# A change to a kernel

A Trainium2 kernel in raw Bass. Each change is traced through the code before it is run; then its result is given, and at the end why.

## The inputs

From the reference program:

~~~python
D_MODEL = 1024
BATCH = 1
SEQ = 512
DEPTH = 2
MEM_LEN = 256
BRANCH_WIDTH = D_MODEL // 2
N_BRANCH = 4
RWKV_HEAD_DIM = 64
RWKV_HEADS = BRANCH_WIDTH // RWKV_HEAD_DIM
RWKV_LORA = 64
RWKV_GN_EPS = 64e-5
MLA_NOPE = 64
MLA_ROPE = 32
MLA_V = 64
MLA_HEADS = BRANCH_WIDTH // MLA_V
MLA_Q_LORA = 3 * D_MODEL // 8
MLA_KV_LORA = D_MODEL // 4
ROPE_THETA = 10000.0
Q_BLOCK = 128
CONV_KERNEL = 31
XATTN_HEADS = 4
XATTN_HEAD_DIM = BRANCH_WIDTH // XATTN_HEADS
DEEPNORM_ALPHA = (2.0 * DEPTH) ** 0.25
DEEPNORM_BETA = (8.0 * DEPTH) ** -0.25
LN_EPS = 1e-5
RMS_EPS = 1e-6
MASK_VALUE = -1e30
RWKV_SHIFT_COLS = 3 * BRANCH_WIDTH + 2 * RWKV_LORA
SPLIT_SIZES = (
    RWKV_SHIFT_COLS, BRANCH_WIDTH,
    MLA_Q_LORA, MLA_KV_LORA, MLA_ROPE, BRANCH_WIDTH,
    2 * BRANCH_WIDTH, BRANCH_WIDTH,
    BRANCH_WIDTH, BRANCH_WIDTH,
    N_BRANCH * D_MODEL,
)
SPLIT_POINTS = tuple(int(s) for s in np.cumsum(SPLIT_SIZES)[:-1])
IN_COLS = int(sum(SPLIT_SIZES))
GRID_W = 64
def setup_inputs(seed=0):
    out = dict(first_inputs(seed))
    for name, value in second_inputs(seed + 1).items():
        if name != "x":
            out[name + "_2"] = value
    return out
def setup_inputs(seed=0):
    import zlib
    import numpy as np
    out = dict(_drawn_inputs(seed))
    spreads = {}
    factors = {'mem': 6.332,
     'b_gate': 8.0,
     'rwkv_w2': 8.0,
     'rwkv_a0': 8.0,
     'rwkv_a2': 2.762,
     'rwkv_k_k': 8.0,
     'rwkv_k_a': 8.0,
     'rwkv_lnx_g': 8.0,
     'rwkv_lnx_b': 8.0,
     'mla_q_norm': 8.0,
     'mla_w_uq': 5.014,
     'mla_kv_norm': 8.0,
     'mla_w_ukv': 3.745,
     'conv_b': 8.0,
     'conv_ln_g': 8.0,
     'conv_ln_b': 8.0,
     'xattn_w_mem_kv': 6.093,
     'ctx_2': 2.781,
     'b_ada_2': 2.886,
     'g_mix_2': 5.601,
     'g_ffn_2': 3.141,
     'q_gain_2': 8.0,
     'k_gain_2': 8.0,
     'pool_scale_2': 6.845}
    for name, (base, spread) in spreads.items():
        noise = np.random.default_rng([zlib.crc32(name.encode()), seed]).standard_normal(out[name].shape)
        drawn = base * np.exp(spread * noise) if base else spread * noise
        out[name] = __import__('jax').numpy.asarray(drawn.astype(out[name].dtype))
    for name, factor in factors.items():
        out[name] = (out[name] * factor).astype(out[name].dtype)
    return out
~~~

## The kernel

This version passes the check below. Parts that the changes do not touch are left out, as marked.

~~~python
from contextlib import ExitStack
import numpy as np
import concourse.bass as bass
from concourse import mybir
from concourse.alu_op_type import AluOpType as ALU
F32 = mybir.dt.float32
I32 = mybir.dt.int32
F32R = mybir.dt.float32r
ACT = mybir.ActivationFunctionType
AX_X = mybir.AxisListType.X
P = 128
T = 512
D = 1024
DK = D // P
W = 512
WT = W // P
NB = 4
# ... lines 18 to 23 left out
TAPS = 31
RW_TILES = 13
# ... lines 26 to 28 left out
RING = 3
PARTS = 2
# ... lines 31 to 39 left out
NPAR = _at
CCOL = {}
# ... lines 42 to 45 left out
    CCOL[_name] = _at
    _at += _n
NCST = _at
# ... lines 49 to 59 left out
    def __init__(self, handles):
        self.handles, self.of = handles, {}
# ... lines 62 to 66 left out
    def __init__(self, W, source, is_split):
        self.ring, self.highs, self.lows, self.arrived, self.used, self.hi_made, self.lo_made = W
        self.source, self.splits = source, is_split
        self.place = {n: s for s, n in enumerate(is_split)}
        self.sent = self.hi_at = self.lo_at = 0
    def send(self, sp, upto):
        for n in range(self.sent, min(upto, NCHUNKS)):
            last = n - RING
            if last in self.place:
                sp.wait_ge(self.lo_made, self.place[last] + 1)
            elif last >= 0:
                sp.wait_ge(self.used, last + 1)
            sp.dma_start(self.ring[:, n % RING, :], self.source(n)).then_inc(self.arrived[n % RING], 16)
        self.sent = max(self.sent, upto)
    def hi(self, nc, act, upto):
        for n in range(self.hi_at, min(upto, NCHUNKS)):
            if n in self.place:
                s = self.place[n]
                self.wait(act, n)
                if s >= PARTS:
                    act.wait_ge(self.used, self.splits[s - PARTS] + 1)
                nc.scalar.activation(self.high(n), self.chunk(n), ACT.Copy).then_inc(self.hi_made, 1)
        self.hi_at = max(self.hi_at, upto)
# ... lines 90 to 97 left out
    def wait_high(self, pe, n):
        pe.wait_ge(self.hi_made, self.place[n] + 1)
    def wait_split(self, pe, n):
        pe.wait_ge(self.lo_made, self.place[n] + 1)
    def chunk(self, n):
        return self.ring[:, n % RING, :]
    def high(self, n):
        return self.highs[:, self.place[n] % PARTS, :]
    def low(self, n):
        return self.lows[:, self.place[n] % PARTS, :]
def with_high(nc, ps, high, xhigh, xlow, start, mark=None):
    mm = nc.tensor.matmul(ps, high, xhigh, start=start, stop=False)
    if mark is not None:
        mm.then_inc(mark, 1)
    nc.tensor.matmul(ps, high, xlow, start=False, stop=False)
def three(nc, ps, high, low, xhigh, xlow, start, stop, mark=None):
    mm = nc.tensor.matmul(ps, high, xhigh, start=start, stop=False)
    if mark is not None:
        mm.then_inc(mark, 1)
    nc.tensor.matmul(ps, high, xlow, start=False, stop=False)
    return nc.tensor.matmul(ps, low, xhigh, start=False, stop=stop)
def tile_of(chunk, k, m=P):
    return chunk[:, k * m:(k + 1) * m]
def build(nc, A):
    with ExitStack() as ctx:
        def sb(name, shape, dt=F32):
            return ctx.enter_context(nc.sbuf_tensor(name, shape, dt))
        pools = [[nc.alloc_semaphore(f"stage{p}_{i}") for i in range(50)] for p in range(2)]
        arrived = [nc.alloc_semaphore(f"chunk_arrived{i}") for i in range(RING)]
        used = nc.alloc_semaphore("chunks_used")
        hi_made, lo_made = nc.alloc_semaphore("high_made"), nc.alloc_semaphore("low_made")
        loaded = nc.alloc_semaphore("loaded")
        stored = nc.alloc_semaphore("stored")
        constants = nc.alloc_semaphore("second_constants")
        PS = ctx.enter_context(nc.psum_tensor("ps", [P, 8, 512], F32))
        turn = [0]
        def stage():
            turn[0] += 1
            return Names(pools[turn[0] % 2]), pools[(turn[0] + 1) % 2]
# ... lines 137 to 139 left out
        XH, XL = sb("x_high", [P, DK, T], F32R)[:, :, :], sb("x_low", [P, DK, T], F32R)[:, :, :]
# ... lines 141 to 145 left out
        stream = Stream(WR, weights, split)
# ... lines 147 to 150 left out
def clear(sp, sems):
    for s in sems:
        sp.sem_clear(s)
class Pair:
    def __init__(self, query, key, value, nkeys, out, group, diagonal=None):
        self.query, self.key, self.value = query, key, value
        self.nkeys, self.out, self.group, self.diagonal = nkeys, out, group, diagonal
        self.blocks = nkeys // P
        per = 3 if self.blocks > 4 else 4
        self.batches = [(u, k, min(per, self.blocks - k)) for u in range(2) for k in range(0, self.blocks, per)]
class Beside:
    def __init__(self, nc, stream, bank, first, high, low, places):
        self.nc, self.stream, self.bank, self.first, self.high, self.low, self.places = nc, stream, bank, first, high, low, places
    def send(self, sp):
        self.stream.send(sp, self.first + len(self.places) + RING - 1)
# ... lines 166 to 169 left out
        stream, n = self.stream, self.first + t
# ... lines 171 to 182 left out
    def scalar(self, act, S, piece):
        t, part = divmod(piece, 3)
        if t >= len(self.places):
            return
        if part == 2:
            act.wait_ge(S("beside"), t + 1)
            self.nc.scalar.activation(self.places[t], self.bank, ACT.Copy).then_inc(S("beside_out"), 1)
        self.stream.hi(self.nc, act, self.first + t + 2)
    def pool(self, pool, piece):
        self.stream.lo(self.nc, pool, self.first + min(piece // 3, len(self.places) - 1) + 2)
def attention(nc, stage, PS, ident, causal, pairs, results, scale, probs, probsT, small, gates=None, opening=None, beside=None):
    S, other = stage()
# ... lines 195 to 222 left out
    with nc.Block() as block:
        @block.sync
        def _(sp):
            if beside is not None:
                beside.send(sp)
            clear(sp, other)
        @block.tensor
        def _(pe):
# ... lines 231 to 239 left out
            def turn(i, late):
                p = pairs[i]
                half = len(p.batches) // 2
                for b in range(half * late, half * late + half):
                    u, kb, n = p.batches[b]
                    pe.wait_ge(S("normed"), 2 * i + u + 1)
                    if first_batch[i] + b >= 2:
                        copier, count = copied[first_batch[i] + b - 2]
# ... lines 248 to 251 left out
            def product(i):
# ... lines 253 to 327 left out
                        nc.gpsimd.tensor_scalar(prob(i, u), prob(i, u), stats[:, 3, n:n + 1], None, ALU.mult).then_inc(S("normed"), 1)
# ... lines 329 to 375 left out
def first(nc, ctx, A, PS, XH, XL, stream, mods, stage, loaded):
    def sb(name, shape, dt=F32):
        return ctx.enter_context(nc.sbuf_tensor(name, shape, dt))
    xh = XH.bitcast(F32)
    used = stream.used
    cst = sb("cst", [P, NCST])
    par = sb("par", [P, NPAR])
    oneless = sb("oneless", [P, 4])
    chunk_decays = sb("chunk_decays", [P, 4 * NCH])
    rope = sb("rope", [P, 2, T])
    BR = sb("BR", [P, NB * WT, T])
    room = ExitStack()
    X = room.enter_context(nc.sbuf_tensor("X", [P, 48 * T], F32))
    def C(name, n=1, k=0):
        a = CCOL[name] + k
        return cst[:, a:a + n]
    def par_col(name, k=0):
        a = PCOL[name] + k
        return par[:, a:a + 1]
# ... lines 395 to 457 stand in the diff
            room = ExitStack()
            X = room.enter_context(nc.sbuf_tensor(f"X{layer}", [P, 48 * T], F32))
        def gemm(pe, bank, n, rhs, done, m=P, base=0, wait_bank=None):
            stream.wait(pe, n)
            for k in range(DK):
                mm = nc.tensor.matmul(PS[base:base + m, bank, 0:rhs.shape[2]], tile_of(stream.chunk(n), k)[:, 0:m],
# ... lines 464 to 475 left out
        n0 = base + FIRST["rwkv"]
# ... lines 477 to 479 left out
        PP = X[:, 26 * T:26 * T + 4 * NCH * 65].rearrange("p (c j t) -> p c j t", c=4, j=NCH)
        PI = XT(31, 4)
        KK, TMP = XT(35, 4), XT(39, 4)
        praw = X[:, 43 * T:43 * T + 2 * 513].rearrange("p (c t) -> p c t", c=2)
        diff = X[:, 43 * T + 2 * 513:45 * T + 2 * 513].rearrange("p (c t) -> p c t", c=2)
# ... lines 485 to 515 stand in the diff
                            nc.tensor.matmul(PS[:, 4 + c, :], C("head_ones", P), TMP[:, c, :], start=True, stop=True).then_inc(S("knorm2"), 1)
                    if i == 10:
                        for c in range(4):
                            pe.wait_ge(S("rkr"), c + 1)
                            pe.wait_ge(S("kfloor"), c + 1)
                            nc.tensor.matmul(PS[:, 4 + c, :], C("head_ones", P), TMP[:, c, :], start=True, stop=True).then_inc(S("bonus_sum"), 1)
# ... lines 522 to 538 left out
            def _(act):
                a = nc.scalar
                def decay(c):
                    act.wait_ge(S("cum"), c + 1)
# ... lines 543 to 549 stand in the diff
                        act.wait_ge(S("zeroed"), 1)
                    if i >= 2:
                        act.wait_ge(S("mixed"), i - 1)
                    a.activation(praw[:, i % 2, 1:T + 1], PS[:, i % 4, :], ACT.Copy).then_inc(S("evicted"), 1)
                    stream.hi(nc, act, n0 + min(i + 3, RW_TILES + 1))
# ... lines 555 to 565 stand in the diff
                    if i == 4:
                        for c in range(4):
                            act.wait_ge(S("kraw"), c + 1)
                            a.activation(TMP[:, c, :], KK[:, c, :], ACT.Square).then_inc(S("ksq"), 1)
# ... lines 570 to 572 left out
                    if i == 6:
                        for c in range(4):
                            act.wait_ge(S("kfloor"), c + 1)
                            a.activation(TMP[:, c, :], TMP[:, c, :], ACT.Ln).then_inc(S("klog"), 1)
                    if i == 7:
                        for c in range(4):
# ... lines 579 to 587 stand in the diff
                v.tensor_scalar(oneless[:, :], par[:, PCOL["k_a"]:PCOL["k_a"] + 4], -1.0, 1.0, ALU.mult, ALU.add).then_inc(S("oneless"), 1)
                for i, t in enumerate(RW_ORDER):
                    dve.wait_ge(S("evicted"), i + 1)
                    v.tensor_tensor(diff[:, i % 2, :], praw[:, i % 2, 0:T], PS[:, i % 4, :], ALU.subtract).then_inc(S("diff"), 1)
                    dve.wait_ge(S("diff"), i + 1)
                    v.scalar_tensor_tensor(out=M[:, t, :], in0=diff[:, i % 2, :], scalar=par_col("mu", t),
                                           in1=PS[:, i % 4, :], op0=ALU.mult, op1=ALU.add).then_inc(S("mixed"), 1)
                    if 1 <= i <= 4:
# ... lines 596 to 606 stand in the diff
                            dve.wait_ge(S("cum"), c + 1)
                            v.tensor_scalar(SG[:, c, :], AA[:, c, :], par_col("k_a", c), oneless[:, c:c + 1], ALU.mult, ALU.add).then_inc(S("kscale"), 1)
                    if i == 4:
# ... lines 610 to 612 left out
                            v.tensor_tensor(M[:, 4 + c, :], M[:, 4 + c, :], SG[:, c, :], ALU.mult).then_inc(S("kmod"), 1)
                    if i == 6:
# ... lines 615 to 620 stand in the diff
                            v.tensor_tensor(KK[:, c, :], KK[:, c, :], SG[:, c, :], ALU.mult).then_inc(S("kk"), 1)
                        for c in range(4):
# ... lines 623 to 642 left out
                for c in range(4):
                    dve.wait_ge(S("bonus_sum"), c + 1)
# ... lines 645 to 650 stand in the diff
        KE, BE = XT(8, 4), XT(26, 4)
        YY = XT(26, 4)
        def heads(i, w=64):
            return X[:, i * T:i * T + 8 * w].rearrange("p (e c t) -> p e c t", e=2, c=4)
        GB, GK = ([X[:, a * T:(a + 2) * T].rearrange("p (h x t) -> p h x t", h=8, x=2) for a in (i, i + 2)] for i in (31, 35))
# ... lines 656 to 709 left out
        S, other = stage()
        with nc.Block() as block:
            @block.sync
            def _(sp):
                clear(sp, other)
# ... lines 715 to 928 left out
        n0 = base + FIRST["mla"]
        QL, QN = XT(4, 5), XT(9, 5)
        SQ, KP, RST = XT(14, 5), XT(19), XT(20, 2)
# ... lines 932 to 934 left out
        S, other = stage()
        with nc.Block() as block:
            @block.sync
            def _(sp):
                stream.send(sp, n0 + 3)
                clear(sp, other)
                stream.send(sp, n0 + 11 + RING - 1)
# ... lines 942 to 960 left out
                    mm = nc.tensor.matmul(PS[:, bank, :], C("ones", P), SQ[:, t, :], start=t in (0, 3), stop=t in (2, 4))
# ... lines 962 to 1080 left out
            def _(pool):
                stream.lo(nc, pool, n0 + 6)
                pool.wait_ge(S("kp_rot"), 1)
                pool.wait_ge(S("rwkv_branch"), 4)
                for h in range(8):
                    nc.gpsimd.tensor_copy(KH[pe_rows, h, :], KPR[pe_rows, :]).then_inc(S("kp_copied"), 1)
                pool.wait_ge(S("kp_copied"), 8)
                stream.lo(nc, pool, n0 + 11 + 1)
# ... lines 1089 to 1099 left out
        SGM, ACC, Y0, SQ, RST = XT(5, 4), XT(9, 4), XT(13, 4), XT(17, 4), XT(21)
# ... lines 1101 to 1104 left out
        S, other = stage()
        with nc.Block() as block:
            @block.sync
            def _(sp):
                sp.dma_start(X[:, 44 * T:48 * T], A["memT"]).then_inc(S("mem"), 16)
                stream.send(sp, ng + RING)
                clear(sp, other)
                stream.send(sp, nm + 8 + RING - 1)
                sp.wait_ge(S("mem"), 16)
# ... lines 1114 to 1127 left out
                    mm = nc.tensor.matmul(PS[:, 0, :], C("ones", P), ACC[:, c, :], start=(c == 0), stop=(c == 3))
# ... lines 1129 to 1133 left out
                    mm = nc.tensor.matmul(PS[:, 1, :], C("ones", P), SQ[:, c, :], start=(c == 0), stop=(c == 3))
# ... lines 1135 to 1182 left out
            def _(dve):
# ... lines 1184 to 1190 left out
                for tap in range(TAPS):
                    for c in range(4):
                        w = par_col("conv_w", c * TAPS + tap)
                        acc = PS[:, c, :]
                        if tap == 0:
                            ins = v.tensor_scalar(acc, H0[:, c, 0:T], w, par_col("conv_b", c), ALU.mult, ALU.add)
                        else:
                            dve.wait_ge(S("tap"), 4 * (tap - 1) + c + 1)
                            ins = v.scalar_tensor_tensor(out=ACC[:, c, :] if tap == TAPS - 1 else acc, in0=H0[:, c, tap:tap + T], scalar=w, in1=acc,
# ... lines 1200 to 1204 left out
                    v.scalar_tensor_tensor(out=Y0[:, c, :], in0=PS[:, 0, :], scalar=-1.0 / W, in1=ACC[:, c, :], op0=ALU.mult, op1=ALU.add).then_inc(S("centred"), 1)
# ... lines 1206 to 1209 left out
                    v.tensor_tensor(Y0[:, c, :], Y0[:, c, :], RST, ALU.mult).then_inc(S("normed"), 1)
            @block.gpsimd
            def _(pool):
                stream.lo(nc, pool, ng + 2)
                for t in range(16):
                    if t < 8:
                        pool.wait_ge(S("silu"), t + 1)
                        nc.gpsimd.tensor_tensor(BR[:, t, :], BR[:, t, :], GNOW[:, t % 4, :], ALU.mult).then_inc(S("gated"), 1)
                    stream.lo(nc, pool, ng + min(t + 3, 16))
                stream.lo(nc, pool, nm + 8 + 1)
# ... lines 1220 to 1226 left out
        attention(nc, stage, PS, ident, None, [memory_pair(p, q) for p in range(2) for q in range(4)],
                  [(BR[:, 12 + 2 * (g // 2):14 + 2 * (g // 2), 256 * (g % 2):256 * (g % 2) + 256], lambda bank: bank.rearrange("p (u t) -> p u t", u=2)) for g in range(4)],
                  128.0 ** -0.5, [XT(0), XT(1), XT(2)], [XT(4), XT(5)], XT(14),
                  [GLATER[:, 4 + 2 * (g // 2):6 + 2 * (g // 2), 256 * (g % 2):256 * (g % 2) + 256] for g in range(4)], gate_conv)
        room.close()
        n0 = base + FIRST["merge"]
        room = ExitStack()
        BL, BH = (room.enter_context(nc.sbuf_tensor(f"branches_{part}{layer}", [P, NB * WT, T], F32R))[:, :, :] for part in ("low", "high"))
        Y = room.enter_context(nc.sbuf_tensor(f"merging{layer}", [P, 18 * T], F32))
        def YT(i, n=1):
            return Y[:, i * T:(i + n) * T] if n == 1 else Y[:, i * T:(i + n) * T].rearrange("p (n t) -> p n t", n=n)
# ... lines 1238 to 1245 left out
        S, other = stage()
        with nc.Block() as block:
# ... lines 1248 to 1303 left out
            def _(dve):
# ... lines 1305 to 1308 left out
                for i in range(32):
# ... lines 1310 to 1320 left out
                        v.tensor_tensor(MG[:, m, :], MG[:, m, :], WEIGHTED[:, n, :], ALU.add).then_inc(S("merged"), 1)
                    if i == 0:
                        dve.wait_ge(S("silu_c"), 1)
                    for t in range(min(48, 48 * i // 30), min(48, 48 * (i + 1) // 30)):
                        dve.wait_ge(S(f"rows{t % 4}"), 16 * (t // 4 + 1))
                        for c in range(2):
                            if 2 * t + c:
                                dve.wait_ge(S("ada"), 2 * t + c)
                            v.tensor_tensor_reduce(PROD, rows_of(t), CB[:, c, :], 1.0, 0.0, ALU.mult, ALU.add, AD[:, t, c:c + 1]).then_inc(S("ada"), 1)
                dve.wait_ge(S("ada"), 96)
                v.tensor_copy(mods[:, layer, :], WEIGHTED[:, 0, 0:96]).then_inc(S("mods"), 1)
            @block.gpsimd
            def _(pool):
                stream.lo(nc, pool, n0 + 48 + 1)
        room.close()
# ... lines 1336 to 1344 stand in the diff
            def _(sp):
                stream.send(sp, n0 + RING)
                clear(sp, other)
                stream.send(sp, n0 + 8 + RING - 1)
            @block.tensor
            def _(pe):
                for t in range(8):
                    if t >= 4:
                        pe.wait_ge(S("residual"), t - 3)
                    if t == 0:
                        stream.wait_high(pe, n0)
                        for k in range(DK):
                            pe.wait_ge(S("merged_low"), k + 1)
                            with_high(nc, PS[:, 0, :], tile_of(stream.high(n0), k), MH[:, k, :], ML[:, k, :], k == 0, used if k == 0 else None)
                        stream.wait_split(pe, n0)
                        for k in range(DK):
                            mm = nc.tensor.matmul(PS[:, 0, :], tile_of(stream.low(n0), k), MH[:, k, :], start=False, stop=(k == DK - 1))
# ... lines 1362 to 1373 stand in the diff
                for k in range(DK):
                    a.activation(MH[:, k, :], MG[:, k, :], ACT.Copy).then_inc(S("merged_high"), 1)
                    if k == 1:
# ... lines 1377 to 1400 stand in the diff
                for k in range(DK):
                    dve.wait_ge(S("merged_high"), k + 1)
                    v.tensor_tensor(ML[:, k, :], MG[:, k, :], MH[:, k, :].bitcast(F32), ALU.subtract).then_inc(S("merged_low"), 1)
                for t in range(8):
                    dve.wait_ge(S("product"), t + 1)
                    v.scalar_tensor_tensor(out=RR[:, t, :], in0=xh[:, t, :], scalar=DEEP_ALPHA, in1=PS[:, t % 4, :], op0=ALU.mult, op1=ALU.add).then_inc(S("residual_high"), 1)
                    dve.wait_ge(S("residual_high"), t + 1)
                    v.scalar_tensor_tensor(out=RR[:, t, :], in0=XL[:, t, :].bitcast(F32), scalar=DEEP_ALPHA, in1=RR[:, t, :], op0=ALU.mult, op1=ALU.add).then_inc(S("residual"), 1)
                    if t:
# ... lines 1410 to 1434 stand in the diff
XB = T + 16
PCOL2 = {}
# ... lines 1437 to 1449 left out
FH = FT // 2
# ... lines 1451 to 1459 left out
def second(nc, ctx, A, PS, XH, XL, stream, mods, stage, constants, stored):
    def sb(name, shape, dt=F32):
        return ctx.enter_context(nc.sbuf_tensor(name, shape, dt))
    cst = sb("cst2", [P, NCST2])
    par = sb("par2", [P, NPAR2])
# ... lines 1465 to 1469 left out
    def C(name, n=1, k=0):
        a = CCOL2[name] + k
        return cst[:, a:a + n]
    def par_col(name, k=0, n=1):
        a = PCOL2[name] + k
        return par[:, a:a + n]
    def tiles_of(X, i, n=1, w=T):
# ... lines 1477 to 1479 left out
    eps = C("eps")
    early = CCOL2["cos"]
    SH1, SC1, GA1, SH2, SC2, GA2 = (8 * i for i in range(6))
    for layer in range(LAYERS):
        update = layer < LAYERS - 1
        base = SECOND + layer * NCHUNK2
        used = stream.used
        room = ExitStack()
        mixed = room.enter_context(nc.sbuf_tensor(f"mixed{layer}", [P, 12 * T], F32))
        lower = ExitStack()
        Y = lower.enter_context(nc.sbuf_tensor(f"tiles{layer}", [P, 32 * T], F32))
        above = ExitStack()
        HC, HCL = (above.enter_context(nc.sbuf_tensor(f"context_{part}{layer}", [P, DK, CTX], F32R))[:, :, :] for part in ("high", "low"))
        def XT(i, n=1, w=T):
            return tiles_of(Y, i, n, w)
# ... lines 1495 to 1522 left out
        class Norm:
            def __init__(self, S, which, shift, sts, scratch, summed=True):
                self.S, self.which, self.shift, self.sts, self.known = S, which, shift, sts, summed
                self.slots = {"x": tiles_of(scratch, 0, 4), "c": tiles_of(scratch, 4, 4 if summed else 8, CTX)}
                self.inverse = {"x": tiles_of(scratch, 6 if summed else 8), "c": tiles_of(scratch, 7 if summed else 9)[:, 0:CTX]}
            def tensor(self, pe, n_first):
                if n_first is not None:
                    nc.tensor.matmul(PS[:, 3, 0:1], C("ones", P), C("ones"), start=True, stop=True).then_inc(used, 1)
# ... lines 1531 to 1538 left out
            def scalar(self, act, upto):
                a, S = nc.scalar, self.S
                def squares(s):
# ... lines 1542 to 1589 left out
            def vector(self, dve):
                S = self.S
                for s in self.sts:
                    nm = s["name"]
                    def normed(t):
                        if t >= 4:
                            dve.wait_ge(S("l" + nm), t - 3)
                        nc.vector.scalar_tensor_tensor(out=self.slots[nm][:, t % 4, :], in0=s["src"][:, t, :], scalar=gain[:, self.which, t, s["k"]:s["k"] + 1],
                                                       in1=self.inverse[nm], op0=ALU.mult, op1=ALU.mult).then_inc(S("normed" + nm), 1)
# ... lines 1599 to 1624 left out
        n0 = base + FIRST2["in"]
# ... lines 1626 to 1645 left out
        S, other = stage()
        norm = Norm(S, 0, SH1, streams, Y[:, 18 * T:28 * T], layer > 0)
# ... lines 1648 to 1775 left out
            def _(pool):
                stream.lo(nc, pool, n0 + 11 + 1)
# ... lines 1778 to 1783 left out
        S, other = stage()
        with nc.Block() as block:
            @block.sync
            def _(sp):
                sp.dma_start(Z[:, 0:8 * T], A["dft"]).then_inc(S("dft"), 16)
                clear(sp, other)
                sp.wait_ge(S("dft"), 16)
# ... lines 1791 to 1794 left out
                def link(ins):
                    done[0] += 1
                    ins.then_inc(S("pool_step"), 1)
                    pool.wait_ge(S("pool_step"), done[0])
# ... lines 1799 to 1887 left out
                def _(sp):
                    stream.send(sp, first + RING)
                    clear(sp, other)
                    stream.send(sp, first + chunks + RING - 1)
# ... lines 1892 to 1945 left out
                        nc.vector.tensor_tensor(low, x, high.bitcast(F32), ALU.subtract).then_inc(S("low" + nm), 1)
# ... lines 1947 to 1959 left out
        with nc.sbuf_tensor(f"mixed_parts{layer}", [P, 24 * T], F32R) as parts:
# ... lines 1961 to 1967 left out
        HC, HCL = (room.enter_context(nc.sbuf_tensor(f"context_again_{part}{layer}", [P, DK, CTX], F32R))[:, :, :] for part in ("high", "low"))
        streams[1].update(h=HC, l=HCL)
        hidden = room.enter_context(nc.sbuf_tensor(f"hidden_parts{layer}", [P, 33 * T], F32R))
        scratch = room.enter_context(nc.sbuf_tensor(f"hidden_scratch{layer}", [P, 8 * T], F32))
# ... lines 1972 to 1981 left out
                def _(sp):
                    stream.send(sp, n0 + RING)
                    clear(sp, other)
                    stream.send(sp, n0 + 2 * FH + RING - 1)
# ... lines 1986 to 2000 left out
                    def high(t):
                        for s in full:
                            act.wait_ge(S("act" + s["name"]), t + 1)
                            nc.scalar.activation(FFN[s["name"]][0][:, t, :], PR[s["name"]][:, t % 2, :], ACT.Copy).then_inc(S("high" + s["name"]), 1)
# ... lines 2005 to 2020 left out
                    def low(t):
                        for s in full:
                            pool.wait_ge(S("high" + s["name"]), t + 1)
                            nc.gpsimd.tensor_tensor(FFN[s["name"]][1][:, t, :], PR[s["name"]][:, t % 2, :], FFN[s["name"]][0][:, t, :].bitcast(F32), ALU.subtract).then_inc(S("low" + s["name"]), 1)
# ... lines 2025 to 2043 left out
    S, other = stage()
    with nc.Block() as block:
        @block.sync
        def _(sp):
            sp.dma_start(A["out"], xT[:, :, :].rearrange("p k t -> p (k t)")).then_inc(stored, 16)
            sp.wait_ge(stored, 16)
# ... lines 2050 to 2126 left out
        low = (t // (2 * n) == s // (2 * n)) & ((t // n) % 2 == 1) & ((s // n) % 2 == 0)
# ... lines 2128 to 2169 left out
        rows = dn[part * FH * P:(part + 1) * FH * P]
# ... lines 2171 to 2197 left out
        lo, hi = np.clip(t - w // 2, 0, n), np.clip(t + w - w // 2, 0, n)
# ... lines 2199 to 2214 left out
    ang = (place[r // 32] * freqs[r % 16][:, None]).astype(np.float32).astype(np.float64)
# ... lines 2216 to 2244 left out
    arrays, A = {}, {}
# ... lines 2246 to 2248 left out
        A[name] = nc.dram_tensor(f"in_{name}", a.shape, mybir.dt.from_np(a.dtype), kind="ExternalInput").ap()
# ... lines 2250 to 2254 left out
~~~

## The check

Each version is built for the chip and then run in the instruction-level simulator with its race detector on. The run must end, and the outputs must be finite and agree with the reference within bounds. A version can fail by a data race, a semaphore race, a deadlock, NaN or inf, wrong values, a read of memory that it has not written, or a refusal by the build. The simulator fills memory that was never written with NaN and refuses most reads of bytes that still belong to an earlier tile.

## Change 1, to the kernel above

~~~diff
--- before.py
+++ after.py
@@ -395,63 +395,112 @@
     def XT(i, n=1, w=T):
         return X[:, i * T:(i + n) * T] if n == 1 else X[:, i * T:i * T + n * w].rearrange("p (n t) -> p n t", n=n)
     ident = C("ident", P)
-    S, other = stage()
-    with nc.Block() as block:
-        @block.sync
-        def _(sp):
+    class Norm1:
+        def __init__(self, S, rst):
+            self.S, self.rst = lambda name: S("ln_" + name), rst
+            self.rows, self.squares, self.run = BR[:, 8:16, :], BR[:, 0:8, :], BR[:, 7, :]
+        def tensor(self, pe):
+            S = self.S
+            nc.tensor.matmul(PS[:, 6, :], C("ones", P), self.run, start=True, stop=True).then_inc(S("sum"), 1)
+            for t in range(8):
+                pe.wait_ge(S("sq"), t + 1)
+                mm = nc.tensor.matmul(PS[:, 7, :], C("ones", P), self.squares[:, t, :], start=(t == 0), stop=(t == 7))
+            mm.then_inc(S("sumsq"), 1)
+        def scalar(self, act):
+            S, a = self.S, nc.scalar
+            for t in range(8):
+                act.wait_ge(S("centred"), t + 1)
+                a.activation(self.squares[:, t, :], self.rows[:, t, :], ACT.Square).then_inc(S("sq"), 1)
+            act.wait_ge(S("sumsq"), 1)
+            a.activation(self.rst, PS[:, 7, :], ACT.Ln, scale=1.0 / D, bias=C("eps", 1, 2)).then_inc(S("log"), 1)
+            act.wait_ge(S("log"), 1)
+            a.activation(self.rst, self.rst, ACT.Exp, scale=-0.5).then_inc(S("rstd"), 1)
+            for t in range(8):
+                act.wait_ge(S("normed"), t + 1)
+                a.activation(self.squares[:, t, :], self.rows[:, t, :], ACT.Identity, scale=par_col("ln_g", t), bias=par_col("ln_b", t)).then_inc(S("x_new"), 1)
+                act.wait_ge(S("x_new"), t + 1)
+                a.activation(XH[:, t, :], self.squares[:, t, :], ACT.Copy).then_inc(S("x_high"), 1)
+        def vector(self, dve):
+            S, v = self.S, nc.vector
+            def normed(t):
+                dve.wait_ge(S("sq"), t + 1)
+                v.tensor_tensor(self.rows[:, t, :], self.rows[:, t, :], self.rst, ALU.mult).then_inc(S("normed"), 1)
+            dve.wait_ge(S("sum"), 1)
+            for t in range(8):
+                v.scalar_tensor_tensor(out=self.rows[:, t, :], in0=PS[:, 6, :], scalar=-1.0 / D, in1=self.rows[:, t, :], op0=ALU.mult, op1=ALU.add).then_inc(S("centred"), 1)
+            dve.wait_ge(S("rstd"), 1)
+            normed(0)
+            normed(1)
+            for t in range(8):
+                dve.wait_ge(S("x_high"), t + 1)
+                v.tensor_tensor(XL[:, t, :], self.squares[:, t, :], xh[:, t, :], ALU.subtract).then_inc(S("x_low"), 1)
+                if t + 2 < 8:
+                    normed(t + 2)
+    class Opening:
+        def __init__(self, S):
+            self.S = lambda name: S("ln_" + name)
+        def sync(self, sp, n0):
+            S = self.S
             for k in range(0, DK, 2):
                 sp.dma_start(X[:, (4 + k) * T:(6 + k) * T], A["xT"][:, k * T:(k + 2) * T]).then_inc(S(f"x_in{k}"), 16)
-                if k == 0:
-                    sp.dma_start(cst[:, :], A["cst1"]).then_inc(loaded, 16)
-                    sp.dma_start(X[64:96, 0:T].bitcast(I32), A["pos"].partition_broadcast(32)).then_inc(loaded, 16)
-            sp.wait_ge(loaded, 32)
-        @block.vector
-        def _(dve):
-            count = [0]
-            def link(ins):
-                count[0] += 1
-                ins.then_inc(S("angle_step"), 1)
-                dve.wait_ge(S("angle_step"), count[0])
-            two_pi = 2.0 * np.pi
-            c1 = float(np.float32(6.28125))
-            c2 = float(np.float32(round((two_pi - c1) * 2 ** 19) / 2 ** 19))
-            c3 = float(np.float32(two_pi - c1 - c2))
-            magic = float(1.5 * 2 ** 23)
-            pos, ang, turns, cosr = (X[64:96, i * T:(i + 1) * T] for i in range(4))
-            rows = slice(64, 96)
-            freq = cst[rows, CCOL["freq"]:CCOL["freq"] + 1]
-            sgn = cst[rows, CCOL["sign"]:CCOL["sign"] + 1]
-            dve.wait_ge(loaded, 32)
-            v = nc.vector
-            link(v.tensor_copy(turns, pos.bitcast(I32)))
-            link(v.tensor_scalar(ang, turns, freq, None, ALU.mult))
-            link(v.tensor_scalar(pos, ang, 1.0 / two_pi, None, ALU.mult))
-            link(v.tensor_scalar(turns, pos, magic, None, ALU.add))
-            link(v.tensor_scalar(turns, turns, magic, None, ALU.subtract))
-            for c in (c1, c2, c3):
-                link(v.scalar_tensor_tensor(out=ang, in0=turns, scalar=-c, in1=ang, op0=ALU.mult, op1=ALU.add))
-            link(v.tensor_scalar(cosr, ang, float(np.pi / 2), None, ALU.add))
-            link(v.tensor_scalar(pos, cosr, float(np.pi), None, ALU.is_gt))
-            link(v.scalar_tensor_tensor(out=cosr, in0=pos, scalar=-two_pi, in1=cosr, op0=ALU.mult, op1=ALU.add))
-            top = float(np.float32(3.1415925))
-            link(v.tensor_scalar(cosr, cosr, top, -top, ALU.min, ALU.max))
-            link(v.tensor_scalar(ang, ang, top, -top, ALU.min, ALU.max))
-            v.memset(oneless[:, :], 0.0).then_inc(S("angles"), 1)
-            dve.wait_ge(S("sines"), 2)
-            v.tensor_scalar(rope[rows, 1, :], rope[rows, 1, :], sgn, None, ALU.mult).then_inc(S("signed"), 1)
-        @block.scalar
-        def _(act):
+                if k < 4:
+                    stream.send(sp, n0 + 1 + k // 2)
+        def constants(self, sp):
+            sp.dma_start(cst[:, :], A["cst1"]).then_inc(loaded, 16)
+            sp.dma_start(rope[64:96, 0, :].bitcast(I32), A["pos"].partition_broadcast(32)).then_inc(loaded, 16)
+        def scalar(self, act, n0):
+            S = self.S
             for k in range(DK):
                 act.wait_ge(S(f"x_in{k // 2 * 2}"), 16)
-                nc.scalar.activation(XH[:, k, :], XT(4 + k), ACT.Copy).then_inc(S("x_hi"), 1)
-            act.wait_ge(S("angles"), 1)
-            nc.scalar.activation(rope[64:96, 0, :], X[64:96, 3 * T:4 * T], ACT.Sin).then_inc(S("sines"), 1)
-            nc.scalar.activation(rope[64:96, 1, :], X[64:96, T:2 * T], ACT.Sin).then_inc(S("sines"), 1)
-        @block.gpsimd
-        def _(pool):
+                nc.scalar.activation(XH[:, k, :], XT(4 + k), ACT.Copy).then_inc(S("x_high"), 1)
+                if k in (1, 3):
+                    stream.hi(nc, act, n0 + 1 + k // 2)
+        def vector(self, dve):
+            S = self.S
             for k in range(DK):
-                pool.wait_ge(S("x_hi"), k + 1)
-                nc.gpsimd.tensor_tensor(XL[:, k, :], XT(4 + k), xh[:, k, :], ALU.subtract).then_inc(S("x_lo"), 1)
+                dve.wait_ge(S("x_high"), k + 1)
+                nc.vector.tensor_tensor(XL[:, k, :], XT(4 + k), xh[:, k, :], ALU.subtract).then_inc(S("x_low"), 1)
+    class Rope:
+        def __init__(self, S):
+            self.S, self.count = lambda name: S("rope_" + name), 0
+            self.ang, self.turns, self.cosr, self.over = (X[64:96, (17 + i) * T:(18 + i) * T] for i in range(4))
+            self.freq = cst[64:96, CCOL["freq"]:CCOL["freq"] + 1]
+            self.sign = cst[64:96, CCOL["sign"]:CCOL["sign"] + 1]
+        def link(self, dve, ins):
+            self.count += 1
+            ins.then_inc(self.S("step"), 1)
+            dve.wait_ge(self.S("step"), self.count)
+        def turns_of(self, dve):
+            v = nc.vector
+            dve.wait_ge(loaded, 32)
+            self.link(dve, v.tensor_copy(self.over, rope[64:96, 0, :].bitcast(I32)))
+            self.link(dve, v.tensor_scalar(self.ang, self.over, self.freq, None, ALU.mult))
+            magic = float(1.5 * 2 ** 23)
+            self.link(dve, v.tensor_scalar(self.over, self.ang, 1.0 / (2.0 * np.pi), None, ALU.mult))
+            self.link(dve, v.tensor_scalar(self.turns, self.over, magic, None, ALU.add))
+            self.link(dve, v.tensor_scalar(self.turns, self.turns, magic, None, ALU.subtract))
+        def reduced(self, dve):
+            v = nc.vector
+            c1 = float(np.float32(6.28125))
+            c2 = float(np.float32(round((2.0 * np.pi - c1) * 2 ** 19) / 2 ** 19))
+            c3 = float(np.float32(2.0 * np.pi - c1 - c2))
+            for c in (c1, c2, c3):
+                self.link(dve, v.scalar_tensor_tensor(out=self.ang, in0=self.turns, scalar=-c, in1=self.ang, op0=ALU.mult, op1=ALU.add))
+        def cosine(self, dve):
+            v = nc.vector
+            self.link(dve, v.tensor_scalar(self.cosr, self.ang, float(np.pi / 2), None, ALU.add))
+            self.link(dve, v.tensor_scalar(self.over, self.cosr, float(np.pi), None, ALU.is_gt))
+            self.link(dve, v.scalar_tensor_tensor(out=self.cosr, in0=self.over, scalar=-2.0 * np.pi, in1=self.cosr, op0=ALU.mult, op1=ALU.add))
+            top = float(np.float32(3.1415925))
+            self.link(dve, v.tensor_scalar(self.cosr, self.cosr, top, -top, ALU.min, ALU.max))
+            v.tensor_scalar(self.ang, self.ang, top, -top, ALU.min, ALU.max).then_inc(self.S("angles"), 1)
+        def sines(self, act):
+            act.wait_ge(self.S("angles"), 1)
+            nc.scalar.activation(rope[64:96, 0, :], self.cosr, ACT.Sin).then_inc(self.S("sines"), 1)
+            nc.scalar.activation(rope[64:96, 1, :], self.ang, ACT.Sin).then_inc(self.S("sines"), 1)
+        def signed(self, dve):
+            dve.wait_ge(self.S("sines"), 2)
+            nc.vector.tensor_scalar(rope[64:96, 1, :], rope[64:96, 1, :], self.sign, None, ALU.mult).then_inc(self.S("signed"), 1)
     for layer in range(LAYERS):
         base = layer * NCHUNK1
         if layer:
@@ -485,31 +534,59 @@
         AR = BR[:, 0:8, :].rearrange("p a t -> p (a t)").rearrange("p (c q x t) -> p c q x t", c=4, q=4, x=2)
         BT, KT = BR[:, 8:12, :], BR[:, 12:16, :]
         S, other = stage()
+        before = Norm1(S, XT(42)) if layer else Opening(S)
+        angles = Rope(S)
         with nc.Block() as block:
             @block.sync
             def _(sp):
-                stream.send(sp, n0 + 1)
-                sp.dma_start(par[:, :], A["par1"][layer, :, :]).then_inc(S("par"), 16)
-                stream.send(sp, n0 + RING)
-                clear(sp, other)
+                if layer == 0:
+                    before.sync(sp, n0)
+                    sp.dma_start(par[:, :], A["par1"][layer, :, :]).then_inc(S("par"), 16)
+                    stream.send(sp, n0 + RING)
+                    before.constants(sp)
+                    clear(sp, other)
+                else:
+                    stream.send(sp, n0 + RING)
+                    clear(sp, other)
+                    sp.wait_ge(before.S("x_new"), 8)
+                    sp.dma_start(par[:, :], A["par1"][layer, :, :]).then_inc(S("par"), 16)
                 stream.send(sp, n0 + RW_TILES + RING - 1)
                 sp.wait_ge(S("par"), 16)
+                if layer == 0:
+                    sp.wait_ge(loaded, 32)
             @block.tensor
             def _(pe):
                 w2a2 = par[:, PCOL["w2a2"]:PCOL["w2a2"] + 512]
-                for i in range(RW_TILES):
+                if layer:
+                    before.tensor(pe)
+                for j in range(2):
+                    stream.wait_high(pe, n0 + j)
+                for k in range(DK):
+                    pe.wait_ge(before.S("x_low"), k + 1)
+                    for j in range(2):
+                        with_high(nc, PS[:, j, :], tile_of(stream.high(n0 + j), k), XH[:, k, :], XL[:, k, :], k == 0, used if j == 0 and k == 0 and n0 else None)
+                for j in range(2):
+                    stream.wait_split(pe, n0 + j)
+                    for k in range(DK):
+                        mm = nc.tensor.matmul(PS[:, j, :], tile_of(stream.low(n0 + j), k), XH[:, k, :], start=False, stop=(k == DK - 1))
+                        if j and k == 0:
+                            mm.then_inc(used, 1)
+                    mm.then_inc(S("product"), 1)
+                for i in range(2, RW_TILES):
                     if i >= 4:
                         pe.wait_ge(S("mixed"), i - 3)
                     gemm3(pe, i % 4, n0 + i, XH, XL, S("product"))
-                    if i == 1:
+                    if i == 2:
                         pe.wait_ge(S("tanh"), 1)
                         for c in range(4):
                             nc.tensor.matmul(PS[:, 4 + c, :], w2a2[0:64, c * P:(c + 1) * P], TH[0:64, :], start=True, stop=True).then_inc(S("lora"), 1)
-                    if i == 2:
+                    if i == 3:
                         for c in range(4):
                             pe.wait_ge(S("gates"), c + 1)
                             nc.tensor.matmul(PS[:, 4 + c, :], w2a2[64:128, c * P:(c + 1) * P], M[64:128, 12, :], start=True, stop=True).then_inc(S("lora"), 1)
                     if i == 5:
+                        if layer == 0:
+                            pe.wait_ge(loaded, 32)
                         pe.wait_ge(S("gates"), 8)
                         for c in range(4):
                             pe.wait_ge(S("ksq"), c + 1)
@@ -543,7 +620,11 @@
                     act.wait_ge(S("first_decay"), 1)
                     a.activation(PP[:, c, :, 1:65], LC[:, c, :].rearrange("p (j t) -> p j t", j=NCH), ACT.Exp, scale=-EXPH).then_inc(S("decays"), 1)
                     a.activation(PI[:, c, :], LC[:, c, :], ACT.Exp, scale=EXPH).then_inc(S("decays"), 1)
-                stream.hi(nc, act, n0 + PARTS)
+                if layer:
+                    stream.hi(nc, act, n0 + PARTS)
+                    before.scalar(act)
+                else:
+                    before.scalar(act, n0)
                 for i in range(RW_TILES):
                     act.wait_ge(S("product"), i + 1)
                     if i == 0:
@@ -555,11 +636,11 @@
                     if i == 0:
                         act.wait_ge(S("mixed"), 1)
                         a.activation(TH[0:64, :], M[0:64, 12, :], ACT.Tanh).then_inc(S("tanh"), 1)
-                    if i == 1:
+                    if i == 2:
                         for c in range(4):
                             act.wait_ge(S("lora"), c + 1)
                             a.activation(SG[:, c, :], PS[:, 4 + c, :], ACT.Sigmoid, bias=par_col("w0", c)).then_inc(S("gates"), 1)
-                    if i == 2:
+                    if i == 3:
                         for c in range(4):
                             act.wait_ge(S("lora"), 4 + c + 1)
                             a.activation(AA[:, c, :], PS[:, 4 + c, :], ACT.Sigmoid, bias=par_col("a0", c)).then_inc(S("gates"), 1)
@@ -579,9 +660,12 @@
                             act.wait_ge(S("klog"), c + 1)
                             act.wait_ge(S("kmod"), c + 1)
                             a.activation(SG[:, c, :], TMP[:, c, :], ACT.Exp, scale=-0.5).then_inc(S("kinv"), 1)
+                    if layer == 0 and i == 11:
+                        angles.sines(act)
             @block.vector
             def _(dve):
                 v = nc.vector
+                before.vector(dve)
                 v.memset(praw[:, :, 0:1], 0.0).then_inc(S("zeroed"), 1)
                 v.memset(PP[:, :, :, 0:1], 1.0).then_inc(S("first_decay"), 1)
                 dve.wait_ge(S("par"), 16)
@@ -596,11 +680,13 @@
                         c = i - 1
                         dve.wait_ge(S("mixed"), i + 1)
                         v.tensor_scalar(KK[:, c, :], M[:, 4 + c, :], par_col("k_k", c), None, ALU.mult).then_inc(S("kraw"), 1)
-                    if i == 2:
+                    if i == 3:
+                        if layer == 0:
+                            dve.wait_ge(loaded, 32)
                         for c in range(4):
                             dve.wait_ge(S("gates"), c + 1)
                             v.tensor_tensor_scan(LC[:, c, :], C("reset", T), SG[:, c, :], 0.0, ALU.mult, ALU.add).then_inc(S("cum"), 1)
-                    if i == 3:
+                    if i == 4:
                         dve.wait_ge(S("oneless"), 1)
                         for c in range(4):
                             dve.wait_ge(S("gates"), 4 + c + 1)
@@ -615,6 +701,13 @@
                         for c in range(4):
                             dve.wait_ge(S("knorm2"), c + 1)
                             v.tensor_scalar(TMP[:, c, :], PS[:, 4 + c, :], 1e-24, None, ALU.max).then_inc(S("kfloor"), 1)
+                    if layer == 0 and i == 7:
+                        dve.wait_ge(S("decays"), 8)
+                        angles.turns_of(dve)
+                    if layer == 0 and i == 8:
+                        angles.reduced(dve)
+                    if layer == 0 and i == 9:
+                        angles.cosine(dve)
                     if i == 8:
                         for c in range(4):
                             dve.wait_ge(S("kinv"), c + 1)
@@ -645,6 +738,8 @@
                     dve.wait_ge(S("done"), 2 * c + 2)
                     dve.wait_ge(S("mixed"), 10 + c)
                     v.tensor_tensor(M[:, c, :], PS[:, 4 + c, :], M[:, 8 + c, :], ALU.mult).then_inc(S("bonus"), 1)
+                if layer == 0:
+                    angles.signed(dve)
         BON = M[:, 0:4, :]
         VF = M[:, 8:12, :]
         TV, TA, TB, TK = XT(4, 4), XT(12, 4), XT(16, 4), XT(20, 4)
@@ -1336,9 +1431,8 @@
         n0 = base + FIRST["out"]
         room = ExitStack()
         MH, ML = (room.enter_context(nc.sbuf_tensor(f"merged_{part}{layer}", [P, DK, T], F32R))[:, :, :] for part in ("high", "low"))
-        RR, SQ = (room.enter_context(nc.sbuf_tensor(name, [P, DK, T], F32))[:, :, :] for name in (f"residuals{layer}", f"residual_squares{layer}"))
-        Y = room.enter_context(nc.sbuf_tensor(f"merged{layer}", [P, 16 * T], F32))
-        RST, RUN = YT(0), YT(1)
+        Y = room.enter_context(nc.sbuf_tensor(f"merged{layer}", [P, 2 * T], F32))
+        RR, RUN = BR[:, 8:16, :], BR[:, 7, :]
         S, other = stage()
         with nc.Block() as block:
             @block.sync
@@ -1362,12 +1456,6 @@
                         mm.then_inc(S("product"), 1)
                     else:
                         gemm3(pe, t % 4, n0 + t, MH, ML, S("product"))
-                pe.wait_ge(S("run"), 7)
-                nc.tensor.matmul(PS[:, 4, :], C("ones", P), RUN, start=True, stop=True).then_inc(S("sum"), 1)
-                for t in range(8):
-                    pe.wait_ge(S("sq"), t + 1)
-                    mm = nc.tensor.matmul(PS[:, 5, :], C("ones", P), SQ[:, t, :], start=(t == 0), stop=(t == 7))
-                mm.then_inc(S("sumsq"), 1)
             @block.scalar
             def _(act):
                 a = nc.scalar
@@ -1377,24 +1465,10 @@
                         stream.hi(nc, act, n0 + 2)
                 for t in range(3, 10):
                     stream.hi(nc, act, n0 + t)
-                a.activation(YT(2)[:, 0:1], C("ones"), ACT.Ln).then_inc(S("table"), 1)
-                act.wait_ge(S("table"), 1)
-                for t in range(8):
-                    act.wait_ge(S("centred"), t + 1)
-                    a.activation(SQ[:, t, :], RR[:, t, :], ACT.Square).then_inc(S("sq"), 1)
-                act.wait_ge(S("sumsq"), 1)
-                a.activation(RST, PS[:, 5, :], ACT.Ln, scale=1.0 / D, bias=C("eps", 1, 2)).then_inc(S("log"), 1)
-                act.wait_ge(S("log"), 1)
-                a.activation(RST, RST, ACT.Exp, scale=-0.5).then_inc(S("rstd"), 1)
-                for t in range(8):
-                    act.wait_ge(S("normed"), t + 1)
-                    a.activation(SQ[:, t, :], RR[:, t, :], ACT.Identity, scale=par_col("ln_g", t), bias=par_col("ln_b", t)).then_inc(S("x_new"), 1)
+                a.activation(Y[:, 0:1], C("ones"), ACT.Ln).then_inc(S("table"), 1)
             @block.gpsimd
             def _(pool):
                 stream.lo(nc, pool, n0 + 9)
-                for t in range(0, 6, 2):
-                    pool.wait_ge(S("x_high"), t + 1)
-                    nc.gpsimd.tensor_tensor(XL[:, t, :], SQ[:, t, :], xh[:, t, :], ALU.subtract).then_inc(S("x_low_pool"), 1)
             @block.vector
             def _(dve):
                 v = nc.vector
@@ -1410,25 +1484,26 @@
                         dve.wait_ge(S("residual"), t + 1)
                         if t > 1:
                             dve.wait_ge(S("run"), t - 1)
+                        if t == 1:
+                            dve.wait_ge(S("merged_low"), 8)
                         v.tensor_tensor(RUN, RR[:, 0, :] if t == 1 else RUN, RR[:, t, :], ALU.add).then_inc(S("run"), 1)
-                dve.wait_ge(S("sum"), 1)
-                for t in range(8):
-                    v.scalar_tensor_tensor(out=RR[:, t, :], in0=PS[:, 4, :], scalar=-1.0 / D, in1=RR[:, t, :], op0=ALU.mult, op1=ALU.add).then_inc(S("centred"), 1)
-                dve.wait_ge(S("rstd"), 1)
-                for t in range(8):
-                    dve.wait_ge(S("sq"), t + 1)
-                    v.tensor_tensor(RR[:, t, :], RR[:, t, :], RST, ALU.mult).then_inc(S("normed"), 1)
-                def low(t):
-                    if t % 2 or t == 6:
-                        dve.wait_ge(S("x_high"), t + 1)
-                        v.tensor_tensor(XL[:, t, :], SQ[:, t, :], xh[:, t, :], ALU.subtract).then_inc(S("x_low"), 1)
-                for t in range(8):
-                    dve.wait_ge(S("x_new"), t + 1)
-                    v.tensor_copy(XH[:, t, :], SQ[:, t, :]).then_inc(S("x_high"), 1)
-                    if t:
-                        low(t - 1)
-                low(7)
         room.close()
+    rst = sb("last_deviation", [P, T])
+    S, other = stage()
+    norm = Norm1(S, rst[:, :])
+    with nc.Block() as block:
+        @block.sync
+        def _(sp):
+            clear(sp, other)
+        @block.tensor
+        def _(pe):
+            norm.tensor(pe)
+        @block.scalar
+        def _(act):
+            norm.scalar(act)
+        @block.vector
+        def _(dve):
+            norm.vector(dve)
 CKV = CTX + T
 FF = 2816
 FT = FF // P
~~~

### Trace

1. Hunks in order.
 - The separate opening stage goes; classes Norm1, Opening and Rope replace it. They touch, among others, BR tiles 0..15, PS banks 6 and 7, XH/XL, X tiles 4..11, 17..20 and 42 (`rst`), `rope`, and semaphores `ln_*`, `rope_*`.
 - The rwkv sync order changes. `loaded` waits appear on sync, PE and DVE.
 - The PE runs chunks n0 and n0+1 together into banks 0 and 1, with new `used` increments. Lora, gates and scans move one tile later.
 - ACT does `stream.hi(nc, act, n0 + PARTS)` then `before.scalar(act)` in layers above 0.
 - DVE starts with `before.vector(dve)`, and the angles go at i = 7, 8, 9.
 - Out stage: RR = BR[8:16], RUN = BR[7]. The layer norm leaves it. A final norm stage follows the layer loop.

2. Layer 0 input. Sync loads X tiles 4..11 in pairs and sends chunks 0 and 1 between them. ACT waits `x_in0`, makes XH 0 and 1, then hi chunk 0; after k=3 it makes hi chunk 1. Splits s=0 and s=1 are below PARTS=2, so neither waits on `used`. PE `wait_high` for both is satisfied. DVE makes XL after each `x_high`. If M occupies X tiles 0..12, could it overwrite X tiles still being read? The first M write waits `evicted` 1, which waits `product` 1, which needs all eight `x_low`. Closed.

3. `used` in layer 0. `n0` is 0, so the first matmul gives nothing. The low matmul with j=1, k=0 gives 1, after every matmul of chunk 0. The Trainium skill's TensorE page states that matmuls start and complete in program order, so the value means chunk 0 is spent. Hi of chunk 2 waits `used >= 1`, and passes. The count thus holds the number of completed chunks, raised here by a matmul of the next chunk.

4. Constants in layer 0. Head-ones matmul at i=5 waits `loaded` 32 on PE; the scan at i=3 waits it on DVE; Rope waits it too. `par` columns are used by DVE after `par` 16, and by ACT after `mixed` or `lora` that follow from DVE. The printed readers are covered.

5. Rope scratch, X tiles 17..20. The definition of LC is left out. DVE waits `decays` 8 before writing, which covers both decay reads of all four LC tiles. `rope[64:96, 0]` holds the positions until the `over` copy; the sines overwrite it after `angles`. `signed` waits `sines` 2. Nothing printed fails here.

6. Out stage buffers. MG's placement is left out, but the new `merged_low` 8 wait before the first RUN write covers both readers of MG, if tile 7 belongs to it. `Y[:, 0:1]` lies inside the new 2T tile. In Norm1, squares tile 7 shares RUN: ACT square 7 waits `centred` 8, DVE centres only after `sum` 1, so the sum matmul has read it. Closed.

7. Layer 1 start, `used` again. Let B be layer 1's n0. The out stage of layer 0 holds chunks B-8..B-1 (eight chunks, last in the layer by `n0 + 8 + RING - 1`). Its t=0 branch raises `used` on its first high matmul, and helper `three` also puts its mark on the first matmul. The low loop of out t=0 raises none, and the removed tail matmuls raised none. When chunk B-1 starts, `used` = B-1. It stays B-1 at the end of the stage.

8. Which highs exist then? `for t in range(3, 10): stream.hi(nc, act, n0 + t)` ends with upto = (B-8)+9 = B+1, so high of chunk B is already made; it needed `used >= B-1`, which is met when chunk B-1 starts. High of chunk B+1 is not made.

9. Layer 1 ACT runs `stream.hi(nc, act, n0 + PARTS)`, upto B+2, so n = B+1. Out chunks and rwkv chunks are split ones (both go through gemm3 or the high/low path), so `self.splits[s - PARTS]` is B-1. The line `act.wait_ge(self.used, self.splits[s - PARTS] + 1)` waits `used >= B`. Who supplies the missing increment?

10. PE in layer 1 runs `before.tensor(pe)`: the bank 6 sum matmul increments `ln_sum`, then PE waits `ln_sq` 1. No increment of `used` is there. `ln_sq` comes from `before.scalar(act)`, which stands after the blocked `stream.hi` on the same queue. So PE waits for ACT, and ACT waits for PE.

11. Would the cycle vanish without the norm? Past it, PE does `stream.wait_high(pe, n0 + j)` for j=0 and j=1 before any matmul. j=1 needs the high of B+1, and the increment to B sits on the first high matmul after that wait. A second cycle is there. The old code issued chunk B alone after waiting for its own high, so the increment came in time. In `second`, Norm has a small matmul with `.then_inc(used, 1)` before its work; Norm1 has none.

12. Can another engine raise `used`? Sync only sends: chunk B+2 reuses the slot of B-1 and waits `lo_made`, which is met. GpSimd makes the low of B+1 from the missing high. DVE centres after `ln_sum`, then waits `ln_rstd`. None raises `used`. LAYERS' definition is left out, but the loop with `if layer:` and DEPTH = 2 gives a layer 1.

13. Semaphore names: layer 0's printed stage uses about forty of 50. The final norm stage has its own turn, and clears the other pool. Neither competes with the finding.

14. The hang in layer 1 is certain on every schedule, since no increment can reach B. Layer 0 shows no earlier failure in the printed lines. The forecast is a deadlock on `used` between ACT's second high chunk and PE.

Verdict before the run: it deadlocks (chance of passing: 4 in 100).

### Result

The version deadlocked.

~~~text
DeadlockException: Deadlock detected!
simulate(): machine quiescent with 57 timeline(s) still parked — deadlock:
  core 0 I-10008: parked on SemWait { wait: SyncWait { sync_type: semaphore, id: 203, ant_name: Some("chunks_used"), wait_mode: sem_ge_imm, wait_value: Some(116), wait_reg: None }, receive_overhead_ns: 8 }
  core 0 I-10209: parked on SemWait { wait: SyncWait { sync_type: semaphore, id: 173, ant_name: Some("stage1_23"), wait_mode: sem_ge_imm, wait_value: Some(1), wait_reg: None }, receive_overhead_ns: 11 }
  core 0 I-9522: parked on SemWait { wait: SyncWait { sync_type: semaphore, id: 150, ant_name: Some("stage1_0"), wait_mode: sem_ge_imm, wait_value: Some(8), wait_reg: None }, receive_overhead_ns: 0 }
[cut]
~~~

## Trying a fix

Steps 9 to 11 found this fault: "chunks_used" waits for 116, which is B, while the count stays at 115. The wait for 8 on "stage1_0" is sync's on `x_new`. The repair must raise `used` before both cycles, so a small matmul takes over that mark.

~~~diff
--- before.py
+++ after.py
@@ -559,4 +559,5 @@
                 w2a2 = par[:, PCOL["w2a2"]:PCOL["w2a2"] + 512]
                 if layer:
+                    nc.tensor.matmul(PS[:, 6, 0:1], C("ones", P), C("ones"), start=True, stop=True).then_inc(used, 1)
                     before.tensor(pe)
                 for j in range(2):
@@ -565,5 +566,5 @@
                     pe.wait_ge(before.S("x_low"), k + 1)
                     for j in range(2):
-                        with_high(nc, PS[:, j, :], tile_of(stream.high(n0 + j), k), XH[:, k, :], XL[:, k, :], k == 0, used if j == 0 and k == 0 and n0 else None)
+                        with_high(nc, PS[:, j, :], tile_of(stream.high(n0 + j), k), XH[:, k, :], XL[:, k, :], k == 0)
                 for j in range(2):
                     stream.wait_split(pe, n0 + j)
~~~

The small matmul follows every matmul of chunk B-1 on PE and waits for nothing, so `used` reaches 116 and ACT proceeds. Dropping the old mark keeps later totals unchanged; layer 0 never had it. The sum matmul then overwrites bank 6 with `start=True`. The final norm stays unmarked, because `second` supplies its own increment. The risk is a fault in layer 1 or the final norm that the hang hid, in buffers whose lines are left out. Chance of passing: 84 in 100.

The patched version passed the check.

The run confirms that the check passes in the simulator; the patched version was not run on a chip. The patch cures the fault: the count rises before either cycle can close. It gives up none of the change and costs one extra matmul. Reading `stage1_0` as sync's `x_new` wait, and counting on an increment in `second` after the final norm, both rest on left-out lines. A mark on the bank 6 sum matmul was not tried.

## Why change 1 failed

The rule is the code's own: an increment must not stand behind a wait that depends on it. It comes from `hi`, which waits for `used` before it refills a high slot, while that count is raised by the matmul after the chunk. Before the change, the tensor queue started the layer's first chunk alone, with no norm in front, so its mark came in time. A chip would hang too: the semaphore waits form a cycle in the program itself.

The trace in hindsight. The forecast of the trace was right. Steps 9 and 10 decided it: the scalar queue's wait for `used >= B` before the norm, and a tensor queue that waits for `ln_sq` first. Step 11 found the second cycle through the j = 1 high part; the patched version supplies the count before both.

Steps 5 and 6 rested on left-out placements of LC and MG, and step 9 took the chunks before B to be split ones from their gemm3 use. Step 12 inferred that a layer 1 exists. The first result confirms that the run gets past layer 0's opening to a wait on `chunks_used`; the patched version settles the doubts on Rope scratch and the `BR` reuse for the simulator only.

To carry over. When a change moves work in front of the matmul that counts the previous chunk as spent, or makes two chunks start together, check that no wait before that matmul depends, through another engine's queue, on the value that this matmul's own increment supplies. A wait that depends only on a lower value, which the count has already reached, is safe.
